# A change to a kernel

A Trainium2 kernel in raw Bass. Each change is traced through the code before it is run; then its result is given, and at the end why.

## The inputs

From the reference program:

~~~python
D_MODEL = 1024
BATCH = 1
SEQ = 256
DEPTH = 1
EPS = 1e-6
GDN_HEADS = 4
GDN_DK = 128
GDN_DV = 128
CONV_K = 4
CHUNK = 64
SWA_HEADS = 8
SWA_DH = 64
DILATED_BRANCHES = ((128, 1), (512, 4), (2048, 16))
SWA_BLOCK = 128
REL_BUCKETS = 32
REL_MAX_DIST = 2048
N_EXPERTS = 32
TOP_K = 4
D_FF = D_MODEL
SWIGLU_LIMIT = 7.0
SWIGLU_ALPHA = 1.702
MOE_BLOCK = 256
IN_WIDTHS = (GDN_HEADS * GDN_DK, GDN_HEADS * GDN_DK, GDN_HEADS * GDN_DV, GDN_HEADS * GDN_DV,
             GDN_HEADS, GDN_HEADS, SWA_HEADS * SWA_DH, SWA_HEADS * SWA_DH, SWA_HEADS * SWA_DH)
IN_DIM = sum(IN_WIDTHS)
CONV_DIM = 2 * GDN_HEADS * GDN_DK + GDN_HEADS * GDN_DV
MIX_WIDTH = GDN_HEADS * GDN_DV + SWA_HEADS * SWA_DH
kernel_name = 'hymba_gdn_dilated_swa_moe'
_drawn_inputs = setup_inputs
def setup_inputs(seed: int = 0) -> dict:
    key = jax.random.key(seed)
    ks = jax.random.split(key, 18)
    f32 = jnp.float32
    L = DEPTH
    nrm = jax.random.normal
    dt = jnp.exp(jax.random.uniform(ks[5], (L, GDN_HEADS), f32, math.log(1e-3), math.log(1e-1)))
    return {
        'x': nrm(ks[0], (BATCH, SEQ, D_MODEL), f32),
        'norm1_w': 1.0 + 0.05 * nrm(ks[1], (L, D_MODEL), f32),
        'w_in': nrm(ks[2], (L, D_MODEL, IN_DIM), f32) * D_MODEL ** -0.5,
        'conv_w': nrm(ks[3], (L, CONV_K, CONV_DIM), f32) * CONV_K ** -0.5,
        'a_log': jnp.log(jax.random.uniform(ks[4], (L, GDN_HEADS), f32, 1.0, 16.0)),
        'dt_bias': dt + jnp.log(-jnp.expm1(-dt)),
        'gdn_norm_w': 1.0 + 0.05 * nrm(ks[6], (L, GDN_DV), f32),
        'q_norm_w': 1.0 + 0.05 * nrm(ks[7], (L, SWA_DH), f32),
        'k_norm_w': 1.0 + 0.05 * nrm(ks[8], (L, SWA_DH), f32),
        'rel_bias': 0.5 * nrm(ks[9], (REL_BUCKETS, SWA_HEADS), f32),
        'w_out': nrm(ks[10], (L, MIX_WIDTH, D_MODEL), f32) * MIX_WIDTH ** -0.5,
        'norm2_w': 1.0 + 0.05 * nrm(ks[11], (L, D_MODEL), f32),
        'w_router': nrm(ks[12], (L, D_MODEL, N_EXPERTS), f32) * D_MODEL ** -0.5,
        'b_router': 0.01 * nrm(ks[13], (L, N_EXPERTS), f32),
        'w_gate_up': nrm(ks[14], (L, N_EXPERTS, D_MODEL, 2 * D_FF), f32) * D_MODEL ** -0.5,
        'b_gate_up': 0.01 * nrm(ks[15], (L, N_EXPERTS, 2 * D_FF), f32),
        'w_down': nrm(ks[16], (L, N_EXPERTS, D_FF, D_MODEL), f32) * D_FF ** -0.5,
        'b_down': 0.01 * nrm(ks[17], (L, N_EXPERTS, D_MODEL), f32),
    }
def setup_inputs(seed=0):
    import zlib
    import numpy as np
    out = dict(_drawn_inputs(seed))
    spreads = {}
    factors = {'k_norm_w': 4.171, 'b_gate_up': 8.0, 'b_down': 8.0}
    for name, (base, spread) in spreads.items():
        noise = np.random.default_rng([zlib.crc32(name.encode()), seed]).standard_normal(out[name].shape)
        drawn = base * np.exp(spread * noise) if base else spread * noise
        out[name] = __import__('jax').numpy.asarray(drawn.astype(out[name].dtype))
    for name, factor in factors.items():
        out[name] = (out[name] * factor).astype(out[name].dtype)
    return out
~~~

## The kernel

This version passes the check below. Parts that the changes do not touch are left out, as marked.

~~~python
import math
from contextlib import ExitStack
import concourse.bass as bass
import numpy as np
from concourse import mybir
ALU = mybir.AluOpType
ACT = mybir.ActivationFunctionType
AX_X = mybir.AxisListType.X
F32 = mybir.dt.float32
I32 = mybir.dt.int32
U32 = mybir.dt.uint32
P = 128
EPS = 1e-6
HG, DK = 4, 128
# ... lines 15 to 18 left out
N_EXP, TOP_K = 32, 4
LIMIT, ALPHA = 7.0, 1.702
SLOTS = 64
MASKED = -1e30
ABSENT = 1024.0
def distance_table(seq):
# ... lines 25 to 30 left out
    held = sum(((dist % dil == 0) & (dist <= window)).astype(np.int32) for window, dil in BRANCHES)
    held = np.where(dist < 0, 0, held)
    table = np.zeros((REL_BUCKETS + 1, seq + P), np.float32)
    table[bucket, np.arange(seq + P)] = 1.0
# ... lines 35 to 54 stand in the diff
        if kind == "gdn":
            n += s in stages
            out[t, s] = n
    return out
# ... lines 59 to 67 stand in the diff
    def mark(self, ins):
        ins.then_inc(self.sem, 1)
        self.n += 1
    def step(self, ins):
        self.mark(ins)
        self.eng.wait_ge(self.sem, self.n)
def hybrid_layer(nc, x, norm1_w, w_in, conv_w, a_log, dt_bias, gdn_norm_w, q_norm_w, k_norm_w,
                 rel_bias, w_out, norm2_w, w_router, b_router, w_gate_up, b_gate_up, w_down,
                 b_down, dist_table, out):
    S, D = x.shape[1], x.shape[2]
    T = S // P
    KT = D // P
    C_GDN = 3 * HG * DK
    C_GATE, C_BA = C_GDN, C_GDN + HG * DK
    C_SWA = C_BA + 2 * HG
    MAXB = N_EXP + (S * TOP_K - N_EXP) // SLOTS + 1
    assert T == 2 and D == 1024 and w_in.shape[2] == C_SWA + 3 * HS * DH
    NB_MAX = MAXB - 1
    TW = S + P
    with ExitStack() as ctx:
        def sb(name, shape, dt=F32):
            return ctx.enter_context(nc.sbuf_tensor(name, shape, dt))
        def sem(name):
            return ctx.enter_context(nc.semaphore(name))
# ... lines 92 to 104 left out
        mats = sb("mats", [P, 6, 512])
        ident = sb("ident", [P, P])
        ones = sb("ones", [P, P])
        ucum = sb("ucum", [P, P])
        ustr = sb("ustr", [P, P])
# ... lines 110 to 114 left out
        col = sb("col", [P, 64])
# ... lines 116 to 121 left out
        nrm = sb("nrm", [P, 8, 32])
        rel = sb("rel", [REL_BUCKETS + 1, HS])
        nbl = sb("nbl", [1, 64], I32)
# ... lines 125 to 130 left out
        MAT = [dict(N=mats[:, 3 * t + 0], L=mats[:, 3 * t + 1], A=mats[:, 3 * t + 2],
                    D=zpm[:, 3 * t + 0], E=zpm[:, 3 * t + 1], F=zpm[:, 3 * t + 2],
# ... lines 133 to 137 left out
        wout = ring[:, 8:12, :].rearrange("p s (j n) -> p (s j) n", n=D)
        bgu = bias[0:N_EXP].rearrange("p h s -> p (h s)")
        bdn = gate[0:N_EXP].rearrange("p t d -> p (t d)")
        wr = sc[:, 0, 0:KT * N_EXP].rearrange("p (k e) -> p k e", e=N_EXP)
        cv = conv[:].rearrange("p c s -> p (c s)").rearrange("p (m n) -> p m n", n=512)
        xg, xgT, gt, up, sg, actT = (cv[:, m] for m in range(6))
        qk = qkT[:].rearrange("p a b s -> p (a b s)").rearrange("p (m n) -> p m n", n=512)
        yb = qk[:, 0]
        SGT = qk[:, 1, 0:S]
        SEL = qk[:, 1, S:S + T * SLOTS].rearrange("p (t s) -> p t s", t=T)
        oh_cur = qk[0:N_EXP, 1, S + T * SLOTS:S + T * SLOTS + SLOTS]
        SG = qk[:, 2, 0:T * 2 * SLOTS].rearrange("p (t s) -> p t s", t=T)
        RM = qk[:, 2, 256:256 + T * MAXB].rearrange("p (t b) -> p t b", t=T)
        GB = qk[:, 2, 256 + T * MAXB:256 + 2 * T * MAXB].rearrange("p (t b) -> p t b", t=T)
        r3 = qk[:, 3]
# ... lines 153 to 166 stand in the diff
        fd_dram = nc.dram_tensor("bias_by_distance", [HS, P, TW], F32, kind="Internal").ap()
        ld_x, ld_nw, ld_ba, ld_small, ld_rel = (sem(n) for n in ("ld_x", "ld_nw", "ld_ba", "ld_small", "ld_rel"))
        ld_win = [sem(f"ld_win{i}") for i in range(4)]
        ld_wout, ld_nw2, ld_wr, ld_moe = sem("ld_wout"), sem("ld_nw2"), sem("ld_wr"), sem("ld_moe")
        ld_slot = [sem(f"ld_slot{i}") for i in range(12)]
        st_dist, ld_bias, st_out = sem("st_dist"), sem("ld_bias"), sem("st_out")
        consts, rel_one = sem("consts"), sem("rel_one")
        dve_step, act_step, pool_step = sem("dve_step"), sem("act_step"), sem("pool_step")
        x_sq, xn_ready, xT_psum, xnT_ready = sem("x_sq"), sem("xn_ready"), sem("xT_psum"), sem("xnT_ready")
        dist_psum, dist_ready, cw_ready = (sem(n) for n in ("dist_psum", "dist_ready", "cw_ready"))
        z_psum, z_evac = sem("z_psum"), sem("z_evac")
        dec_dve, dec_act, g_ready, ug_ready = sem("dec_dve"), sem("dec_act"), sem("g_ready"), sem("ug_ready")
        gc_psum, gcrow_psum, gap_ready, e_ready, emask_ready = (
            sem(n) for n in ("gc_psum", "gcrow_psum", "gap_ready", "e_ready", "emask_ready"))
        swa_sq, swa_ss, swa_root, swa_normed = sem("swa_sq"), sem("swa_ss"), sem("swa_root"), sem("swa_normed")
        qkT_psum = sem("qkT_psum")
        pad_ready, conv_ready, silu_ready, gsilu = sem("pad_ready"), sem("conv_ready"), sem("silu_ready"), sem("gsilu")
        l2_sq, l2_psum, l2_root, l2_done = sem("l2_sq"), sem("l2_psum"), sem("l2_root"), sem("l2_done")
        gdn_psum, gdn_dve, gdn_act = sem("gdn_psum"), sem("gdn_dve"), sem("gdn_act")
        s_psum, s_max, p_exp, p_ready, pt_psum, pt_ready, o_psum, o_ready = (
# ... lines 187 to 193 stand in the diff
        wgu_used, wdn_used = sem("wgu_used"), sem("wdn_used")
        g_min, sig_ready, act_ready, actT_psum, actT_ready = (
            sem(n) for n in ("g_min", "sig_ready", "act_ready", "actT_psum", "actT_ready"))
        S_ready, SG_ready, oh_ready, SGT_psum, SGT_ready = (
            sem(n) for n in ("S_ready", "SG_ready", "oh_ready", "SGT_psum", "SGT_ready"))
        zeroed, xg_psum, xg_ready, xgT_psum, xgT_ready, y_ready, acc_done, out_ready = (
            sem(n) for n in ("zeroed", "xg_psum", "xg_ready", "xgT_psum", "xgT_ready", "y_ready", "acc_done", "out_ready"))
# ... lines 201 to 208 left out
        def heads(ap, h=HG):
# ... lines 210 to 226 left out
        def _(sp):
            sp.dma_start(hx[:], x[0].rearrange("(t p) d -> p t d", p=P)).then_inc(ld_x, 16)
            sp.dma_start(nw[:], norm1_w.to_broadcast([P, D])).then_inc(ld_nw, 16)
# ... lines 230 to 248 left out
            sp.dma_start(nw[:], norm2_w.to_broadcast([P, D])).then_inc(ld_nw2, 16)
# ... lines 250 to 252 left out
            sp.dma_start(bgu, b_gate_up[0]).then_inc(ld_moe, 16)
            sp.wait_ge(gdn_dve, DVE_DONE[1, "N"])
            sp.dma_start(bdn, b_down[0]).then_inc(ld_moe, 16)
# ... lines 256 to 273 left out
        def _(pool):
# ... lines 275 to 304 left out
            for t in range(T):
# ... lines 306 to 308 left out
                st.step(pool.tensor_tensor(heads(m["L"]), heads(m["N"]), wide(gd[:, 2, t], P), ALU.mult))
                st.step(pool.tensor_tensor(heads(m["N"]), heads(m["L"]), each_head(m_in[:]), ALU.mult))
                st.step(pool.tensor_tensor(heads(m["L"]), heads(m["L"]), each_head(m_out[:]), ALU.mult))
                em.mark(pool.tensor_tensor(heads(m["A"]), heads(m["A"]), each_head(ucum[:]), ALU.mult))
            l2, sq = Tally(pool, l2_sq), Tally(pool, swa_sq)
            for u in range(4):
# ... lines 315 to 319 left out
                l2.mark(pool.tensor_tensor(sc[:, u % 2], v, v, ALU.mult))
            for u in range(2 * T):
                pool.wait_ge(z_evac, evacuated(u + 7))
                if u < 2:
                    pool.wait_ge(l2_psum, u + 3)
# ... lines 325 to 330 stand in the diff
            act.dma_start(rel[0:REL_BUCKETS, :], rel_bias).then_inc(ld_rel, 16)
            small = [(gd[:, 0, 0], a_log.to_broadcast([P, HG])),
                     (gd[:, 1, 0], dt_bias.to_broadcast([P, HG])),
                     (col[:, 16:17], gdn_norm_w.rearrange("a d -> d a")),
                     (col[0:DH, 17:18], q_norm_w.rearrange("a d -> d a")),
                     (col[DH:P, 17:18], q_norm_w.rearrange("a d -> d a")),
                     (col[0:DH, 18:19], k_norm_w.rearrange("a d -> d a")),
                     (col[DH:P, 18:19], k_norm_w.rearrange("a d -> d a")),
                     (brt[:], b_router.to_broadcast([P, N_EXP]))]
            for dst, src in small:
                act.dma_start(dst, src).then_inc(ld_small, 16)
# ... lines 342 to 345 left out
            for t in range(T):
                st.step(act.activation(xn[:, t, :], hx[:, t, :], ACT.Square, accum_out=nrm[:, 0, t:t + 1]))
# ... lines 348 to 354 left out
            def evac(u):
                act.wait_ge(z_psum, {1: 1, 0: 2}.get(u, u + 1))
# ... lines 357 to 417 left out
            gdn, pe_, pr = Tally(act, gdn_act), Tally(act, p_exp), Tally(act, pt_ready)
            gs, hs, ht, le = (Tally(act, q) for q in (gsilu, h_sq, hnT_ready, lg_exp))
            for kind, a, s in ORDER:
                if kind == "z":
                    evac(a)
                    if a == 14:
                        act.wait_ge(z_evac, z.n)
# ... lines 425 to 431 left out
                elif kind == "gdn":
                    m, X = MAT[a], bank[2 * a]
                    if s == "M":
                        act.wait_ge(gdn_dve, DVE_DONE[a, 12])
                        gdn.mark(act.activation(m["E"], m["D"], ACT.Square))
                    elif s == "N":
                        act.wait_ge(gdn_dve, DVE_DONE[a, "M"])
                        gdn.mark(act.activation(nrm[:, 6, 4 * a:4 * a + 4], nrm[:, 5, 4 * a:4 * a + 4],
                                                ACT.Sqrt, bias=col[:, 0:1], scale=1.0 / DK))
                    elif s in ACT_STAGES:
                        act.wait_ge(gdn_psum, PE_DONE[a, s])
                        dst = {3: "E", 4: "N", 5: "E", 7: "N", 8: "E", 9: "N"}[s]
                        gdn.mark(act.copy(m[dst], X[:]))
                elif kind == "S":
# ... lines 446 to 448 left out
                    for h in range(n):
                        w = 512 // n
                        pe_.mark(act.activation(sc[:, g % 2, h * w:(h + 1) * w], sc[:, g % 2, h * w:(h + 1) * w],
                                                ACT.Exp, bias=nrm[:, 4, 8 * (g % 2) + h:8 * (g % 2) + h + 1],
                                                accum_out=nrm[:, 4, 16 + 8 * (g % 2) + h:17 + 8 * (g % 2) + h]))
                elif kind == "T":
# ... lines 455 to 457 left out
                    pr.mark(act.copy(pt[:, a % 2], bank[7][:]))
                elif kind == "A":
                    act.wait_ge(h_ready, 2 * a + 2)
                    st.step(act.activation(hn[:, a, :], hx[:, a, :], ACT.Square, accum_out=nrm[:, 0, a:a + 1]))
                    hs.mark(act.activation(nrm[:, 1, a:a + 1], nrm[:, 0, a:a + 1], ACT.Sqrt, bias=col[:, 0:1],
                                           scale=1.0 / D))
                elif kind == "L":
                    for q in range(2):
                        act.wait_ge(hT_psum, 2 * a + q + 1)
                        ht.mark(act.copy(hnT[:, 4 * q:4 * q + 4, a * P:(a + 1) * P], heads(bank[2 * a + q][:])))
                elif kind == "G":
# ... lines 469 to 474 stand in the diff
            act.wait_ge(zeroed, 2)
            yr.mark(act.copy(yb[:, 0:1], yb[:, 0:1]))
            act.wait_ge(tab_ready, 4)
            n_blocks = act.value_load(nbl[0:1, MAXB:MAXB + 1], min_val=N_EXP, max_val=NB_MAX)
            with act.Fori(0, n_blocks) as b:
# ... lines 480 to 482 left out
                act.copy(SGT, bank[7][:, 0:S]).then_inc(SGT_ready, 1)
                act.wait_ge(xg_psum, b + 2)
                act.copy(xg, bank[6][:]).then_inc(xg_ready, 1)
                act.wait_ge(wdn_used, 4 * b + 4)
                act.copy(yb, bank[7][:]).then_inc(y_ready, 1)
        @block.vector
        def _(dve):
# ... lines 490 to 505 left out
            dve.wait_ge(z_evac, evacuated(0))
# ... lines 507 to 533 left out
                    dve.tensor_scalar(MAT[t]["N"][:, h * P:(h + 1) * P], row, mine, 0.0, ALU.subtract, ALU.max)
                    last = dve.tensor_scalar(MAT[t]["A"][:, h * P:(h + 1) * P], row, mine, 0.0,
                                             ALU.subtract, ALU.min)
                gp.mark(last)
            cr, l2 = Tally(dve, conv_ready), Tally(dve, l2_done)
            for u in range(1, 7):
                dve.wait_ge(z_evac, evacuated(u))
# ... lines 541 to 543 left out
                for i in range(1, CONV_K):
                    for c in pair:
                        dve.wait_ge(dve_step, st.n - 1)
                        ins = dve.scalar_tensor_tensor(out=conv[:, c, :], in0=zpad[:, c, i:i + S],
                                                       scalar=cw[:, i, c:c + 1], in1=conv[:, c, :],
                                                       op0=ALU.mult, op1=ALU.add)
# ... lines 550 to 553 left out
            for u in range(4):
                dve.wait_ge(l2_root, u + 1)
                c0 = CONV_AT[u + 1]
                v = conv[:, c0:c0 + 2, :].rearrange("p c s -> p (c s)")
                l2.mark(dve.tensor_tensor(v, v, a1m[:, u], ALU.mult))
            dve.wait_ge(dec_act, 5)
            st.step(dve.tensor_tensor(gd[:, 10], gd[:, 2], gd[:, 7], ALU.mult))
# ... lines 561 to 566 stand in the diff
                    if 8 <= a <= 10:
                        u = a - 8
                        dve.wait_ge(swa_sq, u + 1)
                        ss.mark(dve.reduce_sum(nrm[:, 2, 8 * u:8 * u + 8], heads(sc[:, u % 2], HS), AX_X))
                    continue
                if kind == "n":
                    dve.wait_ge(swa_sq, 4)
                    ss.mark(dve.reduce_sum(nrm[:, 2, 24:32], heads(sc[:, 1], HS), AX_X))
                    dve.wait_ge(swa_root, 1)
                    st.step(dve.reciprocal(nrm[:, 3], nrm[:, 3]))
                    for u in range(2 * T):
# ... lines 578 to 584 stand in the diff
                        dve.wait_ge(h_psum, 2 * a + hf + 1)
                        v = hx[:, a, hf * 512:(hf + 1) * 512]
                        hr.mark(dve.tensor_tensor(v, bank[H_BANK[2 * a + hf]][:], v, ALU.add))
                    continue
                if kind == "R":
                    dve.wait_ge(h_sq, a + 1)
                    dve.wait_ge(ld_nw2, 16)
                    st.step(dve.reciprocal(nrm[:, 1, 2 + a:3 + a], nrm[:, 1, a:a + 1]))
                    for hf in range(2):
                        c = slice(hf * 512, (hf + 1) * 512)
                        hnr.mark(dve.scalar_tensor_tensor(out=hn[:, a, c], in0=hx[:, a, c],
                                                          scalar=nrm[:, 1, 2 + a:3 + a], in1=nw[:, c],
                                                          op0=ALU.mult, op1=ALU.mult))
                    continue
                if kind == "G":
                    dve.wait_ge(lg_psum, a + 1)
                    st.step(dve.tensor_tensor(lg[a], bank[2 * a][:, 0:N_EXP], brt[:], ALU.add))
# ... lines 602 to 604 left out
                    lm.mark(dve.tensor_scalar(nrm[:, 7, a:a + 1], top[a][:, 0:1], -1.0, None, ALU.mult))
                    st.step(dve.max_index(iu, top[a], lg[a]))
                    st.step(dve.tensor_copy(fi, iu))
                    st.step(dve.tensor_tensor(picks[a], iota_e[:].unsqueeze(1).to_broadcast([P, TOP_K, N_EXP]),
                                              wide(fi[:, 0:TOP_K], N_EXP), ALU.is_equal))
                    mr.mark(dve.reduce_sum(mask[a], picks[a].rearrange("p j e -> p e j"), AX_X))
                    dve.wait_ge(lg_exp, a + 1)
# ... lines 612 to 618 stand in the diff
                    X, Y, Z = bank[2 * t], bank[2 * t + 1], bank[4]
                    if s in PE_STAGES:
                        dve.wait_ge(gdn_psum, PE_DONE[t, s])
                    if s == 1:
                        dve.wait_ge(emask_ready, t + 1)
                        st.mark(dve.tensor_tensor(m["N"], X[:], m["N"], ALU.mult))
                        st.mark(dve.tensor_tensor(m["L"], X[:], m["L"], ALU.mult))
                        gdn.mark(dve.tensor_tensor(m["A"], Y[:], m["A"], ALU.mult))
                    elif s == 2:
                        st.step(dve.tensor_copy(m["D"], X[:]))
                        st.step(dve.tensor_tensor(heads(m["G"]), heads(m["D"]), each_head(ident[:]), ALU.add))
                        gdn.mark(dve.tensor_tensor(heads(m["H"]), heads(Z[:]), wide(gd[:, 2, t], P), ALU.mult))
                    elif s == 3:
                        gdn.mark(dve.tensor_copy(m["F"], Y[:]))
                    elif s == 4:
                        st.step(dve.tensor_copy(m["D"], Y[:]))
                        gdn.mark(dve.tensor_tensor(m["G"], Z[:], m["G"], ALU.add))
# ... lines 636 to 640 left out
                        gdn.mark(dve.tensor_copy(m["D"], Y[:]))
# ... lines 642 to 658 left out
                            gdn.mark(dve.tensor_copy(m["D"], X[:]))
                        else:
                            st.step(dve.tensor_tensor(heads(m["F"]), heads(Y[:]), wide(gd[:, 7, t], P), ALU.mult))
                            gdn.mark(dve.tensor_tensor(m["D"], X[:], m["F"], ALU.add))
                    elif s == "M":
                        dve.wait_ge(gdn_act, ACT_DONE[t, "M"])
                        gdn.mark(dve.reduce_sum(nrm[:, 5, 4 * t:4 * t + 4], heads(m["E"]), AX_X))
                    elif s == "N":
                        dve.wait_ge(gdn_act, ACT_DONE[t, "N"])
                        dve.wait_ge(gsilu, 1)
                        st.step(dve.reciprocal(nrm[:, 6, 4 * t:4 * t + 4], nrm[:, 6, 4 * t:4 * t + 4]))
                        st.step(dve.tensor_tensor(heads(m["D"]), heads(m["D"]), wide(nrm[:, 6, 4 * t:4 * t + 4], P),
                                                  ALU.mult))
                        gdn.mark(dve.tensor_tensor(m["D"], m["D"], gate[:, t], ALU.mult))
# ... lines 673 to 678 left out
                if kind == "S":
                    dve.wait_ge(s_psum, g + 1)
# ... lines 681 to 683 left out
                    for r in range(2):
# ... lines 685 to 691 left out
                        st.step(dve.tensor_tensor(o_, i_, b_, ALU.add))
                    c0 = 8 * (g % 2)
                    st.step(dve.reduce_max(nrm[:, 4, c0:c0 + n], heads(sc[:, g % 2], n), AX_X))
                    sm.mark(dve.tensor_scalar(nrm[:, 4, c0:c0 + n], nrm[:, 4, c0:c0 + n], -1.0, None, ALU.mult))
                elif kind == "T":
# ... lines 697 to 699 left out
                    st.step(dve.reciprocal(nrm[:, 4, c0:c0 + n], nrm[:, 4, c0:c0 + n]))
                    v = heads(sc[:, g % 2], n)
                    pr.mark(dve.tensor_tensor(v, v, wide(nrm[:, 4, c0:c0 + n], 512 // n), ALU.mult))
                else:
                    dve.wait_ge(o_psum, g + 1)
                    if g >= 2:
                        orr.mark(dve.tensor_copy(mix_swa[:, g - 2, P:2 * P], bank[7][:, 0:P]))
                    else:
                        orr.mark(dve.tensor_copy(mix_swa[:, 2 * g:2 * g + 2, 0:P],
# ... lines 709 to 721 stand in the diff
            for t in range(T):
                ins = dve.tensor_scalar(SEL[:, t, :], slot2[:, 0, :], rm[t][:, 0:1], None, ALU.is_equal)
            ins.then_inc(S_ready, 1)
# ... lines 725 to 732 stand in the diff
                                             op1=ALU.mult))
            rt = Tally(dve, rt_ready)
            rt.step(dve.scalar_tensor_tensor(out=ohr, in0=since, scalar=-float(SLOTS), in1=oh, op0=ALU.mult,
# ... lines 736 to 751 stand in the diff
                for t in range(T):
                    ins = dve.tensor_scalar(SEL[:, t, :], slot2[:, 0, :], RM[:, t, bass.ds(b + 1, 1)], None,
                                            ALU.is_equal)
                ins.then_inc(S_ready, 1)
                for t in range(T):
                    ins = dve.tensor_scalar(SG[:, t, :], slot2[:].rearrange("p a s -> p (a s)"),
                                            RM[:, t, bass.ds(b, 1)], GB[:, t, bass.ds(b, 1)],
                                            ALU.is_equal, ALU.mult)
# ... lines 760 to 765 left out
                dve.scalar_tensor_tensor(out=up, in0=up, scalar=1.0, in1=gt, op0=ALU.add,
                                         op1=ALU.mult).then_inc(dve_step, 1)
# ... lines 768 to 771 left out
                dve.tensor_tensor(up, up, sg, ALU.mult).then_inc(act_ready, 1)
# ... lines 773 to 777 left out
            for t in range(T):
                for hf in range(2):
                    v = hx[:, t, hf * 512:(hf + 1) * 512]
                    ins = dve.tensor_tensor(v, bank[2 * t + hf][:], v, ALU.add)
                ins.then_inc(out_ready, 1)
        @block.tensor
        def _(pe):
            mm, tp = pe.matmul, pe.transpose
            pe.wait_ge(consts, 17)
            xt = Tally(pe, xT_psum)
            for i in range(2 * T):
                t, q = divmod(i, 2)
                pe.wait_ge(xn_ready, t + 1)
                for k in range(4):
                    ins = tp(bank[i][:, k * P:(k + 1) * P], xn[:, t, (4 * q + k) * P:(4 * q + k + 1) * P],
                             ident[:])
                xt.mark(ins)
            z = Tally(pe, z_psum)
            def ring_bank(user):
                i = RING.index(user)
# ... lines 798 to 813 stand in the diff
                        for k in range(KT):
                            ins = mm(dst[:, 8 * t:8 * t + 8], xnT[:, k, t * P:(t + 1) * P], wba[:, k, :],
                                     start=k == 0, stop=k == KT - 1)
                    z.mark(ins)
                    return
                j, half = divmod(u - 1, 2)
# ... lines 820 to 826 stand in the diff
                    for c in range(2):
                        c0 = (2 * half + c) * P
# ... lines 829 to 835 stand in the diff
            pe.wait_ge(rel_one, 1)
            mm(bank[4][0:HS, 0:TW], rel[:], dtab, start=True, stop=True)
            Tally(pe, dist_psum).mark(tp(bank[4][:, TW:TW + CONV_K * 12], cw_rows, ident[0:CONV_K * 12, 0:CONV_K * 12]))
            unit(0)
            unit(2)
            pe.wait_ge(g_ready, T)
            pe.wait_ge(cw_ready, 1)
            for t in range(T):
                mm(bank[4][:, 4 * t:4 * t + 4], ucum[:], gd[:, 9, t], start=True, stop=True)
                ins = mm(bank[4][:, 8 + 4 * t:12 + 4 * t], ones[:], gd[:, 9, t], start=True, stop=True)
            Tally(pe, gc_psum).mark(ins)
            unit(3)
            gr = Tally(pe, gcrow_psum)
            for t in range(T):
                pe.wait_ge(ug_ready, HG * (t + 1))
                gr.mark(mm(bank[t][:], ones[:], ug[:, t, :], start=True, stop=True))
# ... lines 852 to 856 left out
            for u in (4, 5):
                unit(u)
            l2_sum(0)
            l2_sum(1)
            unit(6)
# ... lines 862 to 864 left out
            gdn = Tally(pe, gdn_psum)
            sp_, pp, op = Tally(pe, s_psum), Tally(pe, pt_psum), Tally(pe, o_psum)
            kT = lambda t, h: conv[:, HG + h, t * P:(t + 1) * P]
            qT = lambda t, h: conv[:, h, t * P:(t + 1) * P]
            vT = lambda t, h: conv[:, 2 * HG + h, t * P:(t + 1) * P]
            hp = Tally(pe, h_psum)
            def project(i, ks):
                t, hf = divmod(i, 2)
                for k in ks:
                    lhsT = mix_gdn[:, k] if k < HG else mix_swa[:, k - HG]
# ... lines 875 to 886 stand in the diff
                if kind == "f":
                    pe.wait_ge(swa_normed, a + 1)
                    dst = ring_bank(f"f{a}")
                    for c in range(4):
                        ins = tp(dst[:, c * P:(c + 1) * P], zswa[:, a, c * P:(c + 1) * P], ident[:])
                    qt.mark(ins)
                    continue
                if kind == "W":
                    if a == 0:
                        pe.wait_ge(ld_wout, 16)
                        pe.wait_ge(o_ready, 2)
                        pe.wait_ge(gdn_dve, DVE_DONE[0, 13])
# ... lines 899 to 910 stand in the diff
                    for q in range(2):
                        pe.wait_ge(hn_ready, 2 * a + q + 1)
                        for k in range(4):
                            c = (4 * q + k) * P
                            ins = tp(bank[2 * a + q][:, k * P:(k + 1) * P], hn[:, a, c:c + P], ident[:])
                        ht.mark(ins)
                    pe.wait_ge(ld_wr, 16)
                    for k in range(KT):
                        if k % 4 == 0:
                            pe.wait_ge(hnT_ready, 2 * a + 1 + (k == 4))
                        ins = mm(bank[2 * a][:, 0:N_EXP], hnT[:, k, a * P:(a + 1) * P], wr[:, k, :],
                                 start=k == 0, stop=k == KT - 1)
                    lp.mark(ins)
                    continue
                if kind == "gdn" and s not in PE_STAGES:
                    continue
                if kind == "gdn":
# ... lines 928 to 938 stand in the diff
                            last = mm(dst[:, c], lhsT(h) if callable(lhsT) else lhsT[:, c],
                                      rhs(h) if callable(rhs) else rhs[:, c], start=start, stop=stop)
                        return last
                    def flip(dst, src):
                        for h in range(HG):
                            c = slice(h * P, (h + 1) * P)
                            last = tp(dst[:, c], src(h) if callable(src) else src[:, c], ident[:])
# ... lines 946 to 950 left out
                    elif s == 2:
                        flip(X, m["N"])
# ... lines 953 to 990 left out
                    elif s == 13:
                        ins = flip(X, m["D"])
                    gdn.mark(ins)
                    continue
                g = a
                if kind == "S":
                    pe.wait_ge(z_evac, len(RING))
                    if g >= 1:
                        pe.wait_ge(s_max, g)
                    for i in range(2 if g >= 2 else 4):
                        r = i % 2
                        pair, qt0, n = (g - 2, 1, S) if g >= 2 else (2 * g + i // 2, 0, P)
                        c0 = 0 if g >= 2 else (i // 2) * P
                        ins = mm(swa_s[r][:, c0:c0 + n], qkT[DH * r:DH * (r + 1), 0, pair, qt0 * P:(qt0 + 1) * P],
                                 qkT[DH * r:DH * (r + 1), 1, pair, 0:n], start=True, stop=True)
# ... lines 1006 to 1018 stand in the diff
                            for j in range(2):
                                ins = mm(bank[7][DH * r:DH * (r + 1), 0:P], zswa[:, 4 + j, h * DH:(h + 1) * DH],
                                         pt[:, g % 2, (2 * r + j) * P:(2 * r + j + 1) * P],
                                         start=j == 0, stop=j == 1)
                    else:
                        for i in range(4):
                            h, r = 4 * g + i, i % 2
                            ins = mm(bank[7][DH * r:DH * (r + 1), (i // 2) * P:(i // 2 + 1) * P],
                                     zswa[:, 4, h * DH:(h + 1) * DH], pt[:, g % 2, i * P:(i + 1) * P],
# ... lines 1028 to 1038 stand in the diff
                    for hf in range(2):
                        last = mm(bank[6][SLOTS * hf:SLOTS * (hf + 1), :], SEL[:, t, :],
                                  hn[:, t, hf * 512:(hf + 1) * 512], start=t == 0, stop=t == T - 1)
                last.then_inc(xg_psum, 1)
            def gather_flip():
# ... lines 1044 to 1062 stand in the diff
                mm(bank[7][:, c], rmT[:, t * P:(t + 1) * P], oh, start=True, stop=False)
                mm(bank[7][:, c], ones[0:N_EXP, :], ohr, start=False, stop=True)
# ... lines 1065 to 1077 stand in the diff
                        last = mm(bank[2 * t + hf][:], SGT[SLOTS * hf:SLOTS * (hf + 1), t * P:(t + 1) * P],
                                  yb[SLOTS * hf:SLOTS * (hf + 1), :], start=False, stop=False,
                                  skip_group_check=True)
                last.then_inc(acc_done, 1)
            n_blocks = pe.value_load(nbl[0:1, MAXB:MAXB + 1], min_val=N_EXP, max_val=NB_MAX)
            def gate_up(b):
# ... lines 1084 to 1086 left out
                for dst, hf, c0 in order:
                    mm(dst[SLOTS * hf:SLOTS * (hf + 1), :], oh_cur, bgu[:, c0:c0 + 512], start=True, stop=False)
                for k in range(KT):
                    pe.wait_ge(ld_slot[k], 16 * (b + 1))
                    c = (k % 4) * P + (k // 4) * SLOTS
                    for dst, hf, c0 in order:
                        last = mm(dst[SLOTS * hf:SLOTS * (hf + 1), :], xgT[:, c:c + SLOTS],
# ... lines 1094 to 1120 left out
            pe.wait_ge(zeroed, 2)
# ... lines 1122 to 1147 left out
~~~

## The check

Each version is built for the chip and then run in the instruction-level simulator with its race detector on. The run must end, and the outputs must be finite and agree with the reference within bounds. A version can fail by a data race, a semaphore race, a deadlock, NaN or inf, wrong values, a read of memory that it has not written, or a refusal by the build. The simulator fills memory that was never written with NaN and refuses most reads of bytes that still belong to an earlier tile.

## Change 1, to the kernel above

~~~diff
--- before.py
+++ after.py
@@ -35,20 +35,22 @@
     table[REL_BUCKETS] = np.where(held > 0, np.log(np.maximum(held, 1)), MASKED)
     return table
 RING = [1, 0, *range(2, 12), "f0", "f1", "f2", "f3"]
-LATE_UNITS = [12, 13, 14]
+LATE_UNITS = {12: 4, 13: 4, 14: 4}
 def attention_order():
     text = ("z7 01 11 z8 02 12 z9 03 13 z10 04 14 n0 z11 f0 f1 05 15 f2 f3 06 16 S0 z12 07 17 S1 08 T0 "
-            "z13 09 O0 0A T1 S2 0B O1 z14 0C 1K T2 S3 0M 18 O2 0N T3 S4 19 0D O3 1A W0 T4 S5 1B O4 1C W1 "
-            "1M T5 A0 O5 1N W2 W3 R0 1D L0 X2 X3 A1 G0 R1 L1 G1")
+            "y13 09 O0 z13 0A T1 S2 0B O1 y14 0C T2 z14 1K S3 18 O2 0M T3 19 0N S4 0D O3 1A W0 T4 X0 S5 1B O4 "
+            "W1 1C X1 1M T5 A0 O5 W2 1N W3 R0 1D L0 G0 X2 X3 A1 B0 C0 R1 L1 G1")
     names = {str(i): i for i in range(10)} | {"A": 10, "B": 11, "C": 12, "D": 13, "K": "K", "M": "M", "N": "N"}
     return [("gdn", int(w[0]), names[w[1]]) if w[0] in "01" else (w[0], int(w[1:]), None)
             for w in text.split()]
 ORDER = attention_order()
-BANK7 = [(kind, a) for kind, a, _ in ORDER if kind in "TO" or (kind == "z" and a in LATE_UNITS)]
 PE_STAGES = {1, 2, 3, 4, 5, 6, 7, "K", 8, 9, 10, 11, 12, 13}
 DVE_STAGES = PE_STAGES | {"M", "N"}
 ACT_STAGES = {3, 4, 5, 7, 8, 9, "M", "N"}
-SHARED_BANK_STAGES = {2, 4, 5, 8, 9, "K"}
+BANK4_STAGES = {2, 4, 5, 8, 9}
+BANK4 = [step for step in ORDER if (step[0] == "gdn" and step[2] in BANK4_STAGES)
+         or (step[0] == "z" and LATE_UNITS.get(step[1]) == 4)]
+BANK7 = [step for step in ORDER if step[0] in "TO" or (step[0] == "z" and LATE_UNITS.get(step[1]) == 7)]
 def stage_counts(stages):
     n, out = 0, {}
     for kind, t, s in ORDER:
@@ -59,9 +61,9 @@
 PE_DONE, DVE_DONE, ACT_DONE = (stage_counts(x) for x in (PE_STAGES, DVE_STAGES, ACT_STAGES))
 GDN_SEQ = [(t, s) for kind, t, s in ORDER if kind == "gdn"]
 def evacuated(user):
-    return (RING + LATE_UNITS).index(user) + 1
+    return (RING + list(LATE_UNITS)).index(user) + 1
 def z_bank(user):
-    return 7 if user in LATE_UNITS else 5 + RING.index(user) % 3
+    return LATE_UNITS[user] if user in LATE_UNITS else 5 + RING.index(user) % 3
 class Tally:
     def __init__(self, eng, sem):
         self.eng, self.sem, self.n = eng, sem, 0
@@ -153,14 +155,14 @@
         top = [r3[:, 16 * t:16 * t + 8] for t in range(T)]
         ex = [r3[:, 16 * t + 8:16 * t + 8 + TOP_K] for t in range(T)]
         picks = [r3[:, 64 + 128 * t:192 + 128 * t].rearrange("p (j e) -> p j e", j=TOP_K) for t in range(T)]
-        shares = [qk[:, 0, 128 * t:128 * t + 128].rearrange("p (j e) -> p j e", j=TOP_K) for t in range(T)]
+        shares = [mats[:, 2, 128 * t:128 * t + 128].rearrange("p (j e) -> p j e", j=TOP_K) for t in range(T)]
         lg = [r3[:, 320 + 32 * t:352 + 32 * t] for t in range(T)]
         mask = [r3[:, 384 + 32 * t:416 + 32 * t] for t in range(T)]
         rm = [r3[:, 448 + 32 * t:480 + 32 * t] for t in range(T)]
         masks, rms = r3[:, 384:448], r3[:, 448:512]
         gates = [qk[:, 2, 32 * t:32 * t + 32] for t in range(T)]
         oh, ohr, since = r3[0:N_EXP, 0:MAXB], r3[0:N_EXP, 64:64 + MAXB], r3[0:N_EXP, 128:128 + MAXB]
-        rmT, gT = qk[0:N_EXP, 0, 0:S], qk[0:N_EXP, 0, S:2 * S]
+        rmT, gT = mats[0:N_EXP, 0, 0:S], mats[0:N_EXP, 1, 0:S]
         more, end, beg = (col[0:N_EXP, c:c + 1] for c in (24, 25, 26))
         bank = [ctx.enter_context(nc.psum_tensor(f"bank{i}", [P, 512], F32)) for i in range(8)]
         swa_s = [bank[5], bank[6]]
@@ -187,7 +189,8 @@
             sem(n) for n in ("s_psum", "s_max", "p_exp", "p_ready", "pt_psum", "pt_ready", "o_psum", "o_ready"))
         h_psum, h_ready, h_sq, hn_ready, hT_psum, hnT_ready = (
             sem(n) for n in ("h_psum", "h_ready", "h_sq", "hn_ready", "hT_psum", "hnT_ready"))
-        lg_psum, lg_max, lg_exp, mask_ready = (sem(n) for n in ("lg_psum", "lg_max", "lg_exp", "mask_ready"))
+        lg_psum, lg_max, lg_exp, mask_ready, gates_ready, gT_psum, gT_ready = (
+            sem(n) for n in ("lg_psum", "lg_max", "lg_exp", "mask_ready", "gates_ready", "gT_psum", "gT_ready"))
         cnt_psum, nb_ready, end_psum, rm_ready, rt_psum, rt_ready, tab_psum, tab_ready = (
             sem(n) for n in ("cnt_psum", "nb_ready", "end_psum", "rm_ready", "rt_psum", "rt_ready", "tab_psum",
                              "tab_ready"))
@@ -325,6 +328,9 @@
                 else:
                     pool.wait_ge(swa_ss, u - 1)
                 sq.mark(pool.tensor_tensor(sc[:, u % 2], zswa[:, u], zswa[:, u], ALU.mult))
+            pool.wait_ge(s_psum, 6)
+            pool.memset(yb, 0.0).then_inc(zeroed, 1)
+            pool.memset(SGT, 0.0).then_inc(zeroed, 1)
         @block.scalar
         def _(act):
             act.dma_start(wba[:], win[:, :, C_BA:C_BA + 2 * HG]).then_inc(ld_ba, 16)
@@ -469,6 +475,11 @@
                     act.wait_ge(lg_max, a + 1)
                     le.mark(act.activation(ex[a], top[a][:, 0:TOP_K], ACT.Exp, bias=nrm[:, 7, a:a + 1],
                                            accum_out=nrm[:, 7, 2 + a:3 + a]))
+                elif kind == "B":
+                    act.wait_ge(gT_psum, a + 1)
+                    Tally(act, gT_ready).mark(act.copy(gT[:, a * P:(a + 1) * P], bank[7][0:N_EXP, a * P:(a + 1) * P]))
+            act.wait_ge(gT_psum, T)
+            Tally(act, gT_ready).mark(act.copy(gT[:, P:2 * P], bank[7][0:N_EXP, P:2 * P]))
             act.wait_ge(xg_psum, 1)
             xr, yr, sr, gr2 = Tally(act, xg_ready), Tally(act, y_ready), Tally(act, sig_ready), Tally(act, SGT_ready)
             xr.mark(act.copy(xg, bank[6][:]))
@@ -561,6 +572,7 @@
             gdn, ss, sn = Tally(dve, gdn_dve), Tally(dve, swa_ss), Tally(dve, swa_normed)
             sm, pr, orr = Tally(dve, s_max), Tally(dve, p_ready), Tally(dve, o_ready)
             hr, hnr, lm, mr = (Tally(dve, q) for q in (h_ready, hn_ready, lg_max, mask_ready))
+            gr2 = Tally(dve, gates_ready)
             n_exp = 0
             for kind, a, s in ORDER:
                 if kind == "z":
@@ -578,7 +590,7 @@
                         sn.mark(dve.tensor_tensor(heads(zswa[:, u], HS), heads(zswa[:, u], HS),
                                                   wide(nrm[:, 3, 8 * u:8 * u + 8], DH), ALU.mult))
                     continue
-                if kind in "fWXL":
+                if kind in "yfWXLBC":
                     continue
                 if kind == "A":
                     for hf in range(2):
@@ -612,7 +624,7 @@
                     st.mark(dve.reciprocal(nrm[:, 7, 4 + a:5 + a], nrm[:, 7, 2 + a:3 + a]))
                     st.step(dve.tensor_tensor(shares[a], picks[a], wide(ex[a], N_EXP), ALU.mult))
                     st.step(dve.reduce_sum(gates[a], shares[a].rearrange("p j e -> p e j"), AX_X))
-                    st.step(dve.tensor_scalar(gates[a], gates[a], nrm[:, 7, 4 + a:5 + a], None, ALU.mult))
+                    gr2.mark(dve.tensor_scalar(gates[a], gates[a], nrm[:, 7, 4 + a:5 + a], None, ALU.mult))
                     continue
                 if kind == "gdn":
                     t, m = a, MAT[a]
@@ -709,13 +721,13 @@
                                                  bank[7][:, 0:S].rearrange("p (q i) -> p q i", q=2)))
             dve.wait_ge(cnt_psum, 1)
             nb = Tally(dve, nb_ready)
-            cnt = bank[3][0:N_EXP, 0:1]
+            cnt = bank[5][0:N_EXP, 0:1]
             st.step(dve.tensor_scalar(more, cnt, float(SLOTS), None, ALU.is_gt))
             for j in range(2, S // SLOTS):
                 ins = dve.scalar_tensor_tensor(out=more, in0=cnt, scalar=float(j * SLOTS), in1=more,
                                                op0=ALU.is_gt, op1=ALU.add)
                 (st.step if j < S // SLOTS - 1 else nb.mark)(ins)
-            st.step(dve.scalar_tensor_tensor(out=rms, in0=bank[2][:, 0:T * N_EXP], scalar=ABSENT, in1=masks,
+            st.step(dve.scalar_tensor_tensor(out=rms, in0=bank[4][:, 0:T * N_EXP], scalar=ABSENT, in1=masks,
                                              op0=ALU.add, op1=ALU.mult))
             rmr = Tally(dve, rm_ready)
             rmr.step(dve.tensor_scalar(rms, rms, -ABSENT, None, ALU.add))
@@ -725,8 +737,8 @@
             dve.tensor_copy(oh_cur, own[:, 0:1].to_broadcast([N_EXP, SLOTS])).then_inc(oh_ready, 1)
             dve.wait_ge(end_psum, 1)
             tr = Tally(dve, tab_ready)
-            st.step(dve.tensor_scalar(col[0:N_EXP, 25:27], bank[3][0:N_EXP, 1:3], float(N_EXP), None, ALU.add))
-            tr.mark(dve.tensor_scalar(nbl[0:1, MAXB:MAXB + 1], bank[3][0:1, 4:5], float(N_EXP), None, ALU.add))
+            st.step(dve.tensor_scalar(col[0:N_EXP, 25:27], bank[5][0:N_EXP, 1:3], float(N_EXP), None, ALU.add))
+            tr.mark(dve.tensor_scalar(nbl[0:1, MAXB:MAXB + 1], bank[5][0:1, 4:5], float(N_EXP), None, ALU.add))
             st.mark(dve.tensor_scalar(since, iota_b[:], beg, 1.0, ALU.subtract, ALU.add))
             st.step(dve.tensor_scalar(oh, iota_b[:], beg, None, ALU.is_ge))
             st.step(dve.scalar_tensor_tensor(out=oh, in0=iota_b[:], scalar=end, in1=oh, op0=ALU.is_lt,
@@ -736,16 +748,13 @@
                                              op1=ALU.mult))
             rt.mark(dve.tensor_tensor(oh, oh, own[:], ALU.add))
             dve.wait_ge(rt_psum, 1)
-            rt.mark(dve.tensor_copy(rmT, bank[4][0:N_EXP, 0:S]))
-            rt.mark(dve.tensor_copy(gT, bank[5][0:N_EXP, 0:S]))
+            rt.mark(dve.tensor_copy(rmT, bank[4][0:N_EXP, P:P + S]))
             dve.wait_ge(tab_psum, 1)
             tr.mark(dve.tensor_copy(nbl[0:1, 0:MAXB], bank[4][0:1, 0:MAXB]))
             tr.mark(dve.tensor_copy(RM, bank[7][:, 0:T * MAXB].rearrange("p (t b) -> p t b", t=T)))
             tr.step(dve.tensor_copy(GB, bank[7][:, 128:128 + T * MAXB].rearrange("p (t b) -> p t b", t=T)))
             dve.wait_ge(xgT_psum, 1)
             dve.tensor_copy(xgT, bank[6][:]).then_inc(xgT_ready, 1)
-            dve.memset(yb, 0.0).then_inc(zeroed, 1)
-            dve.memset(SGT, 0.0).then_inc(zeroed, 1)
             n_blocks = dve.value_load(nbl[0:1, MAXB:MAXB + 1], min_val=N_EXP, max_val=NB_MAX)
             with dve.Fori(0, n_blocks) as b:
                 dve.wait_ge(xg_psum, b + 1)
@@ -798,16 +807,26 @@
                 if i >= 3:
                     pe.wait_ge(z_evac, i - 2)
                 return bank[z_bank(user)]
-            def take_bank7(user):
-                i = BANK7.index(user)
-                kind, a = BANK7[i - 1] if i else ("z", "f2")
-                if kind == "z":
-                    pe.wait_ge(z_evac, evacuated(a))
+            def take_shared(step):
+                for users, first in ((BANK4, None), (BANK7, ("z", "f2", None))):
+                    if step not in users:
+                        continue
+                    i = users.index(step)
+                    kind, a, s = (users[i - 1] if i else first) or ("", 0, None)
+                    if kind == "z":
+                        pe.wait_ge(z_evac, evacuated(a))
+                    elif kind == "gdn":
+                        pe.wait_ge(gdn_dve, DVE_DONE[a, s])
+                    elif kind:
+                        pe.wait_ge(pt_ready if kind == "T" else o_ready, a + 1)
+            def unit(u, ks=range(KT)):
+                if ks[0]:
+                    dst = bank[z_bank(u)]
+                elif u in LATE_UNITS:
+                    take_shared(("z", u, None))
+                    dst = bank[z_bank(u)]
                 else:
-                    pe.wait_ge(pt_ready if kind == "T" else o_ready, a + 1)
-                return bank[7]
-            def unit(u):
-                dst = take_bank7(("z", u)) if u in LATE_UNITS else ring_bank(u)
+                    dst = ring_bank(u)
                 if u == 0:
                     pe.wait_ge(ld_ba, 16)
                     for t in range(T):
@@ -820,7 +839,7 @@
                 pe.wait_ge(ld_win[j % 4], 16 * (j // 4 + 1))
                 w = piece(j)
                 if j >= 3:
-                    for k in range(KT):
+                    for k in ks:
                         ins = mm(dst[:], xnT[:, k, half * P:(half + 1) * P], w[:, k, :],
                                  start=k == 0, stop=k == KT - 1)
                 else:
@@ -829,7 +848,8 @@
                         for k in range(KT):
                             ins = mm(dst[:, c * S:(c + 1) * S], w[:, k, c0:c0 + P], xnT[:, k, :],
                                      start=k == 0, stop=k == KT - 1)
-                z.mark(ins)
+                if ks[-1] == KT - 1:
+                    z.mark(ins)
             pe.wait_ge(xnT_ready, 2 * T)
             unit(1)
             pe.wait_ge(ld_rel, 48)
@@ -875,12 +895,31 @@
                     last = mm(bank[H_BANK[i]][:], lhsT[:, t * P:(t + 1) * P],
                               wout[:, k, hf * 512:(hf + 1) * 512], start=k == HG, stop=k == HG - 1)
                 return last
+            def open_mixture(t, halves):
+                pe.wait_ge(ld_moe, 32)
+                pe.wait_ge(gT_ready, t + 1)
+                for hf in halves:
+                    mm(bank[2 * t + hf][:], gT[:, t * P:(t + 1) * P], bdn[:, hf * 512:(hf + 1) * 512],
+                       start=True, stop=False, skip_group_check=True)
             ht, lp = Tally(pe, hT_psum), Tally(pe, lg_psum)
             for kind, a, s in ORDER:
-                if kind == "z":
-                    unit(a)
-                    if a == 7:
+                if kind in "yz":
+                    halved = ("y", a, None) in ORDER
+                    if kind == "y":
+                        unit(a, range(KT // 2))
+                    else:
+                        unit(a, range(KT // 2 if halved else 0, KT))
+                    if (kind, a) == ("z", 7):
                         pe.wait_ge(l2_done, 4)
+                    continue
+                if kind == "B":
+                    if a == 0:
+                        pe.wait_ge(o_ready, 6)
+                    pe.wait_ge(gates_ready, a + 1)
+                    Tally(pe, gT_psum).mark(tp(bank[7][0:N_EXP, a * P:(a + 1) * P], gates[a], ident[:]))
+                    continue
+                if kind == "C":
+                    open_mixture(a, (0, 1))
                     continue
                 if kind in "nARG":
                     continue
@@ -899,12 +938,10 @@
                     if a == 2:
                         pe.wait_ge(o_ready, 6)
                         pe.wait_ge(s_max, 6)
-                    ins = project(a, range(HG, KT))
-                    if a < 2:
-                        hp.mark(project(a, range(HG)))
+                    project(a, range(HG, KT))
                     continue
                 if kind == "X":
-                    pe.wait_ge(gdn_dve, DVE_DONE[1, 13])
+                    pe.wait_ge(gdn_dve, DVE_DONE[a // 2, 13])
                     hp.mark(project(a, range(HG)))
                     continue
                 if kind == "L":
@@ -928,11 +965,14 @@
                     t, m = a, MAT[a]
                     X, Y, Z = bank[2 * t], bank[2 * t + 1], bank[4]
                     at = GDN_SEQ.index((t, s))
-                    before = [q for q in GDN_SEQ[:at] if q[0] == t or s in SHARED_BANK_STAGES]
+                    before = [q for q in GDN_SEQ[:at] if q[0] == t]
                     if before:
                         pe.wait_ge(gdn_dve, DVE_DONE[before[-1]])
                         if ACT_DONE[before[-1]]:
                             pe.wait_ge(gdn_act, ACT_DONE[before[-1]])
+                    if s == "K":
+                        pe.wait_ge(gdn_dve, DVE_DONE[0, 12])
+                    take_shared((kind, t, s))
                     def product(dst, lhsT, rhs, start=True, stop=True):
                         for h in range(HG):
                             c = slice(h * P, (h + 1) * P)
@@ -1006,13 +1046,13 @@
                     sp_.mark(ins)
                 elif kind == "T":
                     pe.wait_ge(p_ready, g + 1)
-                    take_bank7((kind, g))
+                    take_shared((kind, g, None))
                     for c in range(4):
                         ins = tp(bank[7][:, c * P:(c + 1) * P], sc[:, g % 2, c * P:(c + 1) * P], ident[:])
                     pp.mark(ins)
                 else:
                     pe.wait_ge(pt_ready, g + 1)
-                    take_bank7((kind, g))
+                    take_shared((kind, g, None))
                     if g >= 2:
                         for r in range(2):
                             h = 2 * (g - 2) + r
@@ -1028,11 +1068,11 @@
                                      start=True, stop=True)
                     op.mark(ins)
             pe.wait_ge(mask_ready, T)
-            mm(bank[2][:, 0:32], ustr[:], mask[0], start=True, stop=True)
-            mm(bank[2][:, 32:64], ustr[:], mask[1], start=True, stop=False)
-            mm(bank[2][:, 32:64], ones[:], mask[0], start=False, stop=True)
-            for t in range(T):
-                ins = mm(bank[3][0:N_EXP, 0:1], mask[t], ones[:, 0:1], start=t == 0, stop=t == T - 1)
+            mm(bank[4][:, 0:32], ustr[:], mask[0], start=True, stop=True)
+            mm(bank[4][:, 32:64], ustr[:], mask[1], start=True, stop=False)
+            mm(bank[4][:, 32:64], ones[:], mask[0], start=False, stop=True)
+            for t in range(T):
+                ins = mm(bank[5][0:N_EXP, 0:1], mask[t], ones[:, 0:1], start=t == 0, stop=t == T - 1)
             Tally(pe, cnt_psum).mark(ins)
             def gather():
                 for t in range(T):
@@ -1044,19 +1084,20 @@
                 for c in range(4):
                     last = tp(bank[6][:, c * P:(c + 1) * P], xg[:, c * P:(c + 1) * P], ident[:])
                 last.then_inc(xgT_psum, 1)
+            pe.wait_ge(gates_ready, T)
+            Tally(pe, gT_psum).mark(tp(bank[7][0:N_EXP, P:2 * P], gates[1], ident[:]))
             pe.wait_ge(nb_ready, 1)
+            mm(bank[5][0:N_EXP, 1:2], ucum[0:N_EXP, 0:N_EXP], more, start=True, stop=True)
+            mm(bank[5][0:N_EXP, 2:3], ustr[0:N_EXP, 0:N_EXP], more, start=True, stop=True)
+            Tally(pe, end_psum).mark(mm(bank[5][0:1, 4:5], ones[0:N_EXP, 0:1], more, start=True, stop=True))
             pe.wait_ge(rm_ready, 1)
-            mm(bank[3][0:N_EXP, 1:2], ucum[0:N_EXP, 0:N_EXP], more, start=True, stop=True)
-            mm(bank[3][0:N_EXP, 2:3], ustr[0:N_EXP, 0:N_EXP], more, start=True, stop=True)
-            Tally(pe, end_psum).mark(mm(bank[3][0:1, 4:5], ones[0:N_EXP, 0:1], more, start=True, stop=True))
-            for t in range(T):
-                tp(bank[4][0:N_EXP, t * P:(t + 1) * P], rm[t], ident[:])
+            for t in range(T):
+                ins = tp(bank[4][0:N_EXP, (t + 1) * P:(t + 2) * P], rm[t], ident[:])
+            Tally(pe, rt_psum).mark(ins)
             pe.wait_ge(S_ready, 1)
-            for t in range(T):
-                ins = tp(bank[5][0:N_EXP, t * P:(t + 1) * P], gates[t], ident[:])
-            Tally(pe, rt_psum).mark(ins)
             gather()
-            pe.wait_ge(rt_ready, 4)
+            pe.wait_ge(rt_ready, 3)
+            pe.wait_ge(gT_ready, T)
             mm(bank[4][0:1, 0:MAXB], col[0:N_EXP, 8:9], oh, start=True, stop=True)
             for t in range(T):
                 c = slice(t * MAXB, (t + 1) * MAXB)
@@ -1065,13 +1106,9 @@
                 ins = mm(bank[7][:, 128 + t * MAXB:128 + (t + 1) * MAXB], gT[:, t * P:(t + 1) * P], oh,
                          start=True, stop=True)
             Tally(pe, tab_psum).mark(ins)
-            pe.wait_ge(ld_moe, 32)
-            for t in range(T):
-                for hf in range(2):
-                    mm(bank[2 * t + hf][:], gT[:, t * P:(t + 1) * P], bdn[:, hf * 512:(hf + 1) * 512],
-                       start=True, stop=False, skip_group_check=True)
             pe.wait_ge(xg_ready, 1)
             gather_flip()
+            open_mixture(1, (0, 1))
             def combine():
                 for t in range(T):
                     for hf in range(2):
~~~

### Trace

1. The hunks, in order.
 - `LATE_UNITS` becomes a dict that puts z units 12, 13 and 14 in bank 4. `ORDER` gains words y13, y14, X0, X1, B0, C0. `BANK4` and `BANK7` are derived from `ORDER`.
 - `evacuated` and `z_bank` follow the dict.
 - `shares`, `rmT`, `gT` move from `qk[:, 0]` to `mats`.
 - New semaphores are `gates_ready`, `gT_psum`, `gT_ready`.
 - Pool takes over the zeroing of `yb` and `SGT`, after `s_psum` 6.
 - ACT copies `gT` out of bank 7, once at B0 and once after the loop.
 - DVE marks `gates_ready`, skips the new kinds, and reads counts from bank 5 and ranks from bank 4. `rmT` comes from columns P:P+S of bank 4.
 - PE: `take_shared` replaces `take_bank7`. `unit` takes `ks`. `open_mixture` is added. W only projects the swa part and X finishes. gdn stages call `take_shared`. The routing matmuls move banks.

2. Parsing of the new words. `names` maps digits to integers and A..D to 10..13, so `09` is ("gdn", 0, 9) and `0A` is ("gdn", 0, 10). `y13` gives ("y", 13, None) and `z13` gives ("z", 13, None). On DVE, `if kind in "yfWXLBC": continue` drops the new kinds. "gdn" is not a substring of "yz", so the PE test catches only y and z. The parsing is sound.

3. `h_psum` count. Marks now come only from X, in the order X0, X1, X2, X3, giving 1 to 4. DVE A waits `2 * a + hf + 1`, which is 1, 2 for A0 and 3, 4 for A1. W0 opens with k = 4 (`start=k == HG`) and X0 ends with k = 3 (`stop=k == HG - 1`). W0 waits `o_ready` 2, which covers `mix_swa[:, 0:4, 0:P]`. X0 waits `DVE_DONE[0, 13]`. The accumulation order holds. `H_BANK` itself stands in left-out lines.

4. B0 and C0. `gates_ready` 1 follows DVE's G0, whose read of bank 0 precedes that mark. B0 waits `o_ready` 6, so bank 7 is free of O5. ACT's copy gives `gT_ready` 1, then C0 opens banks 0 and 1. PE already waited on `hnT_ready` inside L0, so ACT's reads of those banks are done. The second transpose needs `gates_ready` 2 and its copy gives `gT_ready` 2. Fresh `Tally` objects on one semaphore do no harm, as `mark` never uses the count. These steps are ordered.

5. Bank 4 ownership. `BANK4` keeps gdn steps with s in {2, 4, 5, 8, 9} and z steps in `LATE_UNITS`, in `ORDER` order. Run by hand: (0,2), (1,2), (0,4), (1,4), (0,5), (1,5), z12, (0,8), (0,9), z13, z14, (1,8), (1,9). The y words are not in this list; z13 is placed where the word `z13` stands.

6. First trips. (0,2) has no predecessor, and `first` is None for bank 4, giving kind "" and no wait. (1,2) waits `DVE_DONE[0, 2]`. Its predecessor was issued earlier on PE, so that clears. z12 waits `DVE_DONE[1, 5]`, and word 15 precedes z12 in the text. (0,8) waits `evacuated(12)`, and z12 precedes 08. Up to here each predecessor is issued before its successor on the PE queue.

7. Middle trip, y13. The text reads `... z12 07 17 S1 08 T0 ` and then `y13 09 O0 z13 0A`. PE at ("y", 13) calls `unit(13, range(KT // 2))`. `ks[0]` is 0, so `if ks[0]:` is false. The branch `elif u in LATE_UNITS: take_shared(("z", 13, None))` runs. The index of z13 in `BANK4` is 9, and the entry before it is ("gdn", 0, 9). The call therefore issues `pe.wait_ge(gdn_dve, DVE_DONE[0, 9])`.

8. Question: can `gdn_dve` reach that value while PE stands at y13? gdn words up to and including 09 are 01 11 02 12 03 13 04 14 05 15 06 16 07 17 08 09, all in `DVE_STAGES`. So `DVE_DONE[0, 9]` is 16 and `DVE_DONE[0, 8]` is 15. On DVE, stage 9 first runs `dve.wait_ge(gdn_psum, PE_DONE[t, s])`, since 9 is in `PE_STAGES`. `PE_DONE[0, 9]` is also 16. PE marks `gdn_psum` for 09 only when it reaches word 09, which stands after y13 in its own stream.

9. Could another engine or a later DVE step supply the sixteenth increment? `gdn_psum` is raised by PE's `gdn.mark(ins)` alone among printed lines, in `ORDER` order. `gdn_dve` is raised by DVE's `gdn.mark`, whose totals are what `DVE_DONE` counts, one per stage. The stage-9 body on DVE lies partly in left-out lines, but it sits behind the `gdn_psum` wait in any case. Each engine follows its own instruction stream, as the Trainium skill's architecture page says, so PE's wait holds back its later 09 matmuls. The cycle is PE at y13 waits for DVE 09, DVE 09 waits for PE 09, PE 09 stands behind y13.

10. Had that wait not been there, the same order would have 09 writing bank 4 between the two halves of unit 13. As printed, the wait stops PE first, so that collision is never reached. y14 is different: its `BANK4` predecessor is z13, whose word precedes y14, and only 0C and T2 lie between y14 and z14. Neither is in `BANK4`, so unit 14 is consistent.

11. Remaining places, briefly. K waits `DVE_DONE[0, 12]`, and 0C precedes 1K in the text, so it clears. Pool's `yb` and `SGT` memsets wait `s_psum` 6, after the last score matmul has read `qkT`. `rt_ready` 3 matches three marks: `rt.step`, `rt.mark` of `oh`, and `rmT`. PE's move of gates to bank 7 waits `gates_ready` T. Each closes, and none comes earlier than y13.

12. Weighing. The wait cycle at y13 depends on no timing: it holds on every schedule, because the predecessor in `BANK4` is computed from z13's place while the wait is issued at y13's place, ahead of word 09. PE, then DVE and ACT, stop for ever. The forecast is a hang, met before any output is written.

Verdict before the run: it deadlocks (chance of passing: 3 in 100).

### Result

The version deadlocked.

~~~text
DeadlockException: Deadlock detected!
simulate(): machine quiescent with 20 timeline(s) still parked — deadlock:
  core 0 I-1545: parked on SemWait { wait: SyncWait { sync_type: semaphore, id: 165, ant_name: Some("gdn_dve"), wait_mode: sem_ge_imm, wait_value: Some(16), wait_reg: None }, receive_overhead_ns: 12 }
  core 0 I-295: parked on SemWait { wait: SyncWait { sync_type: semaphore, id: 167, ant_name: Some("s_psum"), wait_mode: sem_ge_imm, wait_value: Some(6), wait_reg: None }, receive_overhead_ns: 35 }
  core 0 I-444: parked on SemWait { wait: SyncWait { sync_type: semaphore, id: 164, ant_name: Some("gdn_psum"), wait_mode: sem_ge_imm, wait_value: Some(16), wait_reg: None }, receive_overhead_ns: 8 }
  core 0 I-801: parked on SemWait { wait: SyncWait { sync_type: semaphore, id: 164, ant_name: Some("gdn_psum"), wait_mode: sem_ge_imm, wait_value: Some(16), wait_reg: None }, receive_overhead_ns: 7 }
[cut]
~~~

## Trying a fix

Step 9 names the cycle. The parked wait on `gdn_dve` for 16 is PE's at y13, and the two on `gdn_psum` for 16 fit stage 09; `s_psum` 6 is Pool's. The repair puts word y13 after 09, the `BANK4` predecessor of z13.

~~~diff
--- before.py
+++ after.py
@@ -39,5 +39,5 @@
 def attention_order():
     text = ("z7 01 11 z8 02 12 z9 03 13 z10 04 14 n0 z11 f0 f1 05 15 f2 f3 06 16 S0 z12 07 17 S1 08 T0 "
-            "y13 09 O0 z13 0A T1 S2 0B O1 y14 0C T2 z14 1K S3 18 O2 0M T3 19 0N S4 0D O3 1A W0 T4 X0 S5 1B O4 "
+            "09 y13 O0 z13 0A T1 S2 0B O1 y14 0C T2 z14 1K S3 18 O2 0M T3 19 0N S4 0D O3 1A W0 T4 X0 S5 1B O4 "
             "W1 1C X1 1M T5 A0 O5 W2 1N W3 R0 1D L0 G0 X2 X3 A1 B0 C0 R1 L1 G1")
     names = {str(i): i for i in range(10)} | {"A": 10, "B": 11, "C": 12, "D": 13, "K": "K", "M": "M", "N": "N"}
~~~

PE now issues 09 before it waits for `gdn_dve` 16, so DVE can supply that count. Only O0, which uses bank 7, lies between the halves of unit 13, and bank 4 keeps one owner. All counts and both halves stay. The remaining risk is a fault further on that the hang hid: K no longer in the bank 4 list, the moved `gT` and `shares`, or the routing banks, whose left-out users cannot be checked. Chance of passing: 83 in 100.

The patched version passed the check.

The run confirms that the one moved word ends the hang and that no second fault stood behind it in the simulator; the patched version was not run on a chip. It cures the fault: the list, the waits and both halves of unit 13 stay. It gives up having that unit's first half queued ahead of stage 09; the half now waits until DVE is done with 09. The other split unit needs no such move: `z14` follows `z13` in `BANK4`, and the word `z13` stands before `y14`. The bank moves passed only together, so no single one is proven.

## Why change 1 failed

The deciding rule comes from the code: PE cannot pass a wait that its own later matmul must satisfy. Before the change each late unit was one word, so its place in the bank list and the place of its wait were the same, and its predecessor was always issued already. Splitting the unit parted the two places. A chip would hang too: the Trainium skill's hang page lists unsatisfiable semaphore waits as a cause.

The trace in hindsight. The forecast was right. Steps 7 and 8 decided it, and they hold. Step 9 leaned on DVE lines partly left out; the parked `gdn_psum` waits settle that. Step 10's bank 4 collision was rightly marked as unreached; the patched version rules it out, since 09 now precedes both halves. Step 11 closed its places briefly and did not test the move of `gT` and `rmT` into `mats` against the gdn matrices; the patched version leaves that move as it is, which settles it for the simulator only.

To carry over. When one unit of work is split into an early and a late part but its place in a shared-bank order list is taken from the late word, check that the wait issued at the early word names a predecessor that the same engine has already issued.
